# A change to a kernel

A Trainium2 kernel in raw Bass. Each change is traced through the code before it is run; then its result is given, and at the end why.

## The inputs

From the reference program:

~~~python
D_MODEL = 1024
BATCH = 1
SEQ = 1024
DEPTH = 1
HEAD_DIM = 64
NSA_HEADS = 8
NSA_KV_GROUPS = 2
NSA_HPG = NSA_HEADS // NSA_KV_GROUPS
FOX_HEADS = 8
CMP_LEN = 32
CMP_STRIDE = 16
SEL_LEN = 64
N_SEL = 16
WINDOW = 512
Q_BLOCK = 128
N_EXPERT_GROUPS = 4
EXPERTS_PER_GROUP = 8
N_EXPERTS = N_EXPERT_GROUPS * EXPERTS_PER_GROUP
EXPERT_TOP_K = 2
D_EXPERT = D_MODEL // 2
MOE_BLOCK = 128
NORM_EPS = 1e-6
NEG = -1e30
FORCE = 1e9
NSA_W = NSA_HEADS * HEAD_DIM
NSA_KV_W = NSA_KV_GROUPS * HEAD_DIM
FOX_W = FOX_HEADS * HEAD_DIM
IN_SIZES = (NSA_W, 6 * NSA_KV_W, 3 * NSA_HEADS, 3 * FOX_W, FOX_HEADS, 2 * D_MODEL)
D_IN = sum(IN_SIZES)
IN_SPLITS = tuple(int(v) for v in np.cumsum(IN_SIZES)[:-1])
kernel_name = "hybrid_nsa_fox_hmoe_block"
_drawn_inputs = setup_inputs
def setup_inputs(seed: int = 0) -> dict:
    key = jax.random.key(seed)
    ks = jax.random.split(key, 26)
    f32 = jnp.float32
    L = DEPTH
    nrm = lambda k, shape, fan: jax.random.normal(k, shape, f32) * fan ** -0.5
    gain = lambda k: 1.0 + 0.05 * jax.random.normal(k, (L, D_MODEL), f32)
    return {
        "x": jax.random.normal(ks[0], (BATCH, SEQ, D_MODEL), f32),
        "c": jax.random.normal(ks[1], (BATCH, D_MODEL), f32),
        "w_ada": 0.5 * nrm(ks[2], (L, D_MODEL, 6 * D_MODEL), D_MODEL),
        "b_ada": 0.02 * jax.random.normal(ks[3], (L, 6 * D_MODEL), f32),
        "g_pre_mix": gain(ks[4]),
        "g_post_mix": gain(ks[5]),
        "g_pre_ffn": gain(ks[6]),
        "g_post_ffn": gain(ks[7]),
        "w_in": nrm(ks[8], (L, D_MODEL, D_IN), D_MODEL),
        "b_forget": jax.random.uniform(ks[9], (L, FOX_HEADS), f32, 1.0, 6.0),
        "cmp_pe_k": 0.1 * jax.random.normal(ks[10], (L, CMP_LEN, HEAD_DIM), f32),
        "cmp_w1_k": nrm(ks[11], (L, CMP_LEN, HEAD_DIM, HEAD_DIM), CMP_LEN * HEAD_DIM),
        "cmp_w2_k": nrm(ks[12], (L, HEAD_DIM, HEAD_DIM), HEAD_DIM),
        "cmp_pe_v": 0.1 * jax.random.normal(ks[13], (L, CMP_LEN, HEAD_DIM), f32),
        "cmp_w1_v": nrm(ks[14], (L, CMP_LEN, HEAD_DIM, HEAD_DIM), CMP_LEN * HEAD_DIM),
        "cmp_w2_v": nrm(ks[15], (L, HEAD_DIM, HEAD_DIM), HEAD_DIM),
        "w_o_nsa": nrm(ks[16], (L, NSA_W, D_MODEL), NSA_W),
        "w_o_fox": nrm(ks[17], (L, FOX_W, D_MODEL), FOX_W),
        "w_out": nrm(ks[18], (L, D_MODEL, D_MODEL), D_MODEL),
        "w_router_group": nrm(ks[19], (L, D_MODEL, N_EXPERT_GROUPS), D_MODEL),
        "b_router_group": 0.01 * jax.random.normal(ks[20], (L, N_EXPERT_GROUPS), f32),
        "w_router_expert": nrm(ks[21], (L, D_MODEL, N_EXPERTS), D_MODEL),
        "b_router_expert": 0.01 * jax.random.normal(ks[22], (L, N_EXPERTS), f32),
        "w_exp_gate": nrm(ks[23], (L, N_EXPERTS, D_MODEL, D_EXPERT), D_MODEL),
        "w_exp_up": nrm(ks[24], (L, N_EXPERTS, D_MODEL, D_EXPERT), D_MODEL),
        "w_exp_down": nrm(ks[25], (L, N_EXPERTS, D_EXPERT, D_MODEL), D_EXPERT),
    }
def setup_inputs(seed=0):
    import zlib
    import numpy as np
    out = dict(_drawn_inputs(seed))
    spreads = {}
    factors = {'g_post_ffn': 4.124, 'cmp_pe_k': 5.979, 'b_router_group': 3.826, 'b_router_expert': 3.504}
    for name, (base, spread) in spreads.items():
        noise = np.random.default_rng([zlib.crc32(name.encode()), seed]).standard_normal(out[name].shape)
        drawn = base * np.exp(spread * noise) if base else spread * noise
        out[name] = __import__('jax').numpy.asarray(drawn.astype(out[name].dtype))
    for name, factor in factors.items():
        out[name] = (out[name] * factor).astype(out[name].dtype)
    return out
~~~

## The kernel

This version passes the check below. Parts that the changes do not touch are left out, as marked.

~~~python
from contextlib import ExitStack
import concourse.bass as bass
from concourse import mybir
ALU = mybir.AluOpType
ACT = mybir.ActivationFunctionType
AX = mybir.AxisListType
F32 = mybir.dt.float32
F32R = mybir.dt.float32r
I32 = mybir.dt.int32
U32 = mybir.dt.uint32
P = 128
S = 1024
D = 1024
NT = S // P
ND = D // P
HD = 64
NSA_HEADS, NSA_GROUPS, FOX_HEADS = 8, 2, 8
CMP_LEN, CMP_STRIDE = 32, 16
# ... lines 19 to 28 left out
C_GL = 1280
C_QB, C_KB, C_VB = 1304, 1816, 2328
C_F = 2840
C_MG = 2848
N_OVF = 2 * S // (P + 1)
N_COL = N_EXP + N_OVF + 1
Q_SLOTS = 2
class Chain:
    def __init__(self, eng, sem, base=0):
        self.eng, self.sem, self.base, self.n = eng, sem, base, 0
    def link(self, instruction):
        instruction.then_inc(self.sem, 1)
        self.n += 1
        self.eng.wait_ge(self.sem, self.base + self.n)
def allocator(nc, ctx):
    def sb(name, shape, dt=F32, side="left"):
        return ctx.enter_context(nc.sbuf_tensor(name, shape, dt, side=side))
    def ps(name, shape, dt=F32):
        return ctx.enter_context(nc.psum_tensor(name, shape, dt))
    def sem(name):
        return ctx.enter_context(nc.semaphore(name))
    return sb, ps, sem
class Constants:
    def __init__(self, sb):
        self.ident, self.ident_r = sb("ident", [P, P]), sb("ident_r", [P, P], F32R)
        self.ones, self.eps = sb("ones", [P, P]), sb("eps", [P, 1])
        self.csilu = sb("csilu", [P, ND])
def constants(nc, g, d):
    with ExitStack() as ctx:
        sb, ps, sem = allocator(nc, ctx)
# ... lines 59 to 63 left out
        loaded, made, turned, copied, exped, step = (
            sem(n) for n in ("c_loaded", "c_made", "c_turned", "c_copied", "c_exped", "c_step"))
        block = ctx.enter_context(nc.Block())
        @block.sync
        def _(sp):
            sp.dma_start(crow[:, :], d["c"].rearrange("a (k p) -> (a k) p", p=P)).then_inc(loaded, 16)
        @block.gpsimd
        def _(pool):
            pool.memset(g.ident[:, :], 0.0).then_inc(step, 1)
            pool.memset(g.ones[:, :], 1.0).then_inc(step, 1)
            pool.memset(g.eps[:, :], EPS).then_inc(step, 1)
            pool.wait_ge(step, 3)
            pool.affine_select(out=g.ident[:, :], in_=g.ident[:, :], compare_op=ALU.not_equal, fill=1.0,
                               base=0, pattern=[[-1, P]], channel_multiplier=1).then_inc(made, 1)
        @block.tensor
        def _(pe):
            pe.wait_ge(loaded, 16)
            pe.wait_ge(made, 1)
            pe.transpose(cps[:, :], crow[:, :], g.ident[0:ND, 0:ND]).then_inc(turned, 1)
        @block.scalar
        def _(act):
            act.wait_ge(turned, 1)
            act.activation(cexp[:, :], cps[:, :], ACT.Exp, scale=-1.0).then_inc(exped, 1)
        @block.vector
        def _(dve):
            dve.wait_ge(exped, 1)
            chain = Chain(dve, copied)
            chain.link(dve.tensor_copy(ccol[:, :], cps[:, :]))
# ... lines 92 to 133 stand in the diff
                        chain.link(dve.scalar_tensor_tensor(
# ... lines 135 to 202 stand in the diff
                                    tps[s][1][:, :].rearrange("p (k t) -> p k t", t=P)).then_inc(out_d, 1)
        @block.tensor
# ... lines 205 to 210 stand in the diff
                    pe.wait_ge(shifted, i + 1)
                    pe.wait_ge(out_a, i + 1)
                    pe.wait_ge(out_d, i + 1)
                    for k in range(ND):
# ... lines 215 to 226 stand in the diff
        fln = sb("f_ln", [P, NT, FOX_HEADS])
        gexp = sb("gate_exp", [P, NT, NG])
        fT = sb("f_turned", [FOX_HEADS, S])
# ... lines 230 to 245 stand in the diff
        @block.gpsimd
        def _(pool):
            pool.memset(valid[:, :], 1.0).then_inc(made, 1)
            pool.memset(zero[:, :], 0.0).then_inc(made, 1)
            pool.wait_ge(made, 2)
            pool.affine_select(out=valid[:, :], in_=valid[:, :], compare_op=ALU.is_ge, fill=0.0,
                               base=-(CMP_LEN - 1), pattern=[[0, 1]], channel_multiplier=1).then_inc(made, 1)
        @block.tensor
        def _(pe):
            pe.wait_ge(loaded, 48)
            for i in range(NT):
                for k in range(ND):
# ... lines 258 to 263 stand in the diff
            last.then_inc(turned, 1)
        @block.scalar
        def _(act):
            act.wait_ge(multiplied, 1)
            act.activation(gexp[:, :, :], logits[:, :, 0:NG], ACT.Exp, scale=-1.0).then_inc(aexp, 1)
            act.wait_ge(step, 3)
# ... lines 270 to 275 stand in the diff
            dve.wait_ge(aexp, 1)
            chain = Chain(dve, step)
            chain.link(dve.tensor_tensor(f[:, :, :], logits[:, :, NG:],
                                         bf[:, :].unsqueeze(1).to_broadcast([P, NT, FOX_HEADS]), ALU.add))
            chain.link(dve.tensor_scalar(fneg[:, :, :], f[:, :, :], -1.0, None, ALU.mult))
            chain.link(dve.tensor_tensor(fneg[:, :, :], f[:, :, :], fneg[:, :, :], ALU.min))
            chain.link(dve.tensor_scalar_add(gexp[:, :, :], gexp[:, :, :], 1.0))
            chain.link(dve.reciprocal(gates[:, :, :], gexp[:, :, :]))
            dve.wait_ge(aexp, 3)
            chain.link(dve.tensor_scalar(f[:, :, :], f[:, :, :], 0.0, None, ALU.min))
            chain.link(dve.tensor_tensor(fln[:, :, :], f[:, :, :], fln[:, :, :], ALU.subtract))
            dve.wait_ge(made, 3)
            cmp_gates = gates[:, 0, :].rearrange("p (h b) -> p h b", b=3)[:, :, 0]
            chain.link(dve.tensor_scalar(cmp_gates, cmp_gates, valid[:, 0:1], None, ALU.mult))
            dve.wait_ge(turned, 1)
            dve.tensor_tensor_scan(fT[:, 0:512], fps[0][:, :], zero[:, 0:512], 0.0, ALU.add, ALU.add
                                   ).then_inc(turned, 1)
            dve.wait_ge(turned, 2)
            dve.tensor_tensor_scan(fT[:, 512:S], fps[1][:, :], zero[:, 512:S], fT[:, 511:512], ALU.add, ALU.add
                                   ).then_inc(step, 1)
CR_SCORE = 2
CR_TURN = 6
# ... lines 298 to 302 left out
class Unit:
    def __init__(self, h, i, k0, nk, br, first):
        self.h, self.i, self.k0, self.nk, self.br, self.first = h, i, k0, nk, br, first
# ... lines 306 to 310 left out
class AttentionBuffers:
    def __init__(self, nc, ctx, tag):
        sb, ps, sem = allocator(nc, ctx)
        self.tag, self.counts = tag, {}
        self.S = [ps(f"{tag}_S{s}", [P, S]) for s in range(2)]
# ... lines 316 to 327 left out
        self.probs, self.turned = sem(f"{tag}_probs"), sem(f"{tag}_turned")
# ... lines 329 to 333 left out
        self.w_loaded, self.cleared = sem(f"{tag}_w_loaded"), sem(f"{tag}_cleared")
def in_register(eng, a, value):
    if eng.engine not in a.counts:
# ... lines 337 to 339 left out
def attend_pe(pe, g, a, units, t, operands):
    N, C = len(units), n_chunks(units)
    before = [n_chunks(units[:n]) for n in range(N + 1)]
# ... lines 343 to 345 left out
        q, ks, _, mask = operands(u)
# ... lines 347 to 384 left out
    for half in range(2):
# ... lines 386 to 389 left out
def attend_act(act, a, units, t):
    N, C = len(units), n_chunks(units)
    before = [n_chunks(units[:n]) for n in range(N + 1)]
    u0, c0, h0 = t * N, t * (C + Y_CHUNKS), t * C
    def exps(n):
# ... lines 395 to 398 left out
        act.activation(x, x, ACT.Exp, bias=a.low[:, n % 4:n % 4 + 1], scale=-1.0,
                       accum_out=a.rsum[:, n % 4:n % 4 + 1]).then_inc(a.probs, 1)
# ... lines 401 to 414 left out
def attend_dve(dve, a, units, t, bias_of, gated, yT):
    N, C = len(units), n_chunks(units)
    before = [n_chunks(units[:n]) for n in range(N + 1)]
    u0, c0, h0 = t * N, t * (C + Y_CHUNKS), t * C
    def add_bias(n):
# ... lines 420 to 422 left out
        count = in_register(dve, a, c0 + (chunks + CR_TURN))
        dve.wait_ge(a.score_read, CR_SCORE)
        dve.wait_ge(a.turned, count)
        dve.tensor_tensor_reduce(out=a.X[n % 2][:, 0:u.nk], in0=a.S[n % 2][:, 0:u.nk], in1=bias_of(u),
                                 scale=1.0, scalar=3e38, op0=ALU.add, op1=ALU.min,
                                 accum_out=a.low[:, n % 4:n % 4 + 1]).then_inc(a.score_read, 1)
# ... lines 429 to 474 left out
    for half in range(2):
# ... lines 476 to 478 left out
def attend_pool(pool, a, units, t, gate_of):
    N = len(units)
    u0 = t * N
    def guard(n):
        c = slice(n % 4, n % 4 + 1)
        count = in_register(pool, a, u0 + n + 1)
# ... lines 485 to 498 left out
    for half in range(2):
# ... lines 500 to 509 left out
LOW, HIGH = slice(0, HD), slice(HD, P)
# ... lines 511 to 514 left out
    for h, part in enumerate((LOW, HIGH)):
        last = dve.scalar_tensor_tensor(out=q[h][HIGH, :], in0=ps[part, :], scalar=NEG_SCALE,
                                        in1=q[h][LOW, :].bitcast(F32), op0=ALU.mult, op1=ALU.subtract)
    return last
def keys_act(act, ps, k_hi):
    for h, part in enumerate((LOW, HIGH)):
        act.activation(k_hi[h][LOW, :], ps[part, :], ACT.Copy)
        last = act.activation(k_hi[h][HIGH, :], ps[part, :], ACT.Copy)
    return last
def keys_dve(dve, ps, k_hi, k_lo):
    for h, part in enumerate((LOW, HIGH)):
        dve.tensor_tensor(k_lo[h][LOW, :], ps[part, :], k_hi[h][LOW, :].bitcast(F32), ALU.subtract)
        last = dve.tensor_tensor(k_lo[h][HIGH, :], ps[part, :], k_hi[h][LOW, :].bitcast(F32), ALU.subtract)
# ... lines 528 to 533 left out
def fox(nc, g, d, hT, yT, fsum_dram, y_dram):
    units = [Unit(h=h, i=i, k0=0, nk=(i + 1) * P, br=0, first=True) for h in range(2) for i in range(NT)]
    N = len(units)
    PAIRS = FOX_HEADS // 2
    with ExitStack() as ctx:
        sb, ps, sem = allocator(nc, ctx)
# ... lines 540 to 550 left out
        block = ctx.enter_context(nc.Block())
        @block.sync
        def _(sp):
# ... lines 554 to 563 left out
            for j in range(N_COL - N_EXP):
                sp.dma_start(y_dram[(N_EXP + j) * P:(N_EXP + j + 1) * P, :], zero[:, :]).then_inc(blanked, 16)
# ... lines 566 to 570 left out
        def _(pe):
            pe.wait_ge(masked, 4)
            with pe.Fori(0, PAIRS) as t:
                pe.wait_ge(a.score_read, t * N + CR_SCORE)
                pe.wait_ge(a.w_loaded, t * 48 + 48)
                project_columns(pe, a, 0, wq, hT)
                project_columns(pe, a, 1, wk, hT)
                pe.wait_ge(a.proj_d, t * 3 + 2)
                project_rows(pe, a, 0, wv, hT)
                pe.wait_ge(a.proj_d, t * 3 + 4)
                attend_pe(pe, g, a, units, t, operands)
        @block.scalar
        def _(act):
            with act.Fori(0, PAIRS) as t:
                act.wait_ge(a.proj_done, t * 3 + 1)
                queries_act(act, a.S[0], q).then_inc(a.proj_a, 1)
                act.wait_ge(a.proj_done, t * 3 + 2)
                keys_act(act, a.S[1], k_hi).then_inc(a.proj_a, 1)
                act.wait_ge(a.proj_done, t * 3 + 3)
                values_act(act, a.S[0], v).then_inc(a.proj_a, 1)
                attend_act(act, a, units, t)
        @block.gpsimd
        def _(pool):
            pool.sem_inc(a.sum_used, CR_FAC)
            pool.memset(mask_f[:, :], 0.0).then_inc(masked, 1)
            pool.memset(zero[:, :], 0.0).then_inc(blank, 1)
            pool.wait_ge(masked, 1)
            pool.affine_select(out=mask_f[:, :], in_=mask_f[:, :], compare_op=ALU.is_ge, fill=2.0 ** 99, base=0,
                               pattern=[[-1, P]], channel_multiplier=1).then_inc(masked, 1)
            with pool.Fori(0, PAIRS) as t:
                attend_pool(pool, a, units, t, None)
        @block.vector
        def _(dve):
# ... lines 604 to 607 left out
            dve.sem_inc(a.turned, CR_TURN)
# ... lines 609 to 611 left out
            dve.tensor_copy(mask[:, :], mask_f[:, :]).then_inc(masked, 1)
            dve.tensor_copy(g.ident_r[:, :], g.ident[:, :]).then_inc(masked, 1)
            with dve.Fori(0, PAIRS) as t:
                dve.wait_ge(a.proj_a, t * 3 + 1)
                queries_dve(dve, a.S[0], q).then_inc(a.proj_d, 1)
                dve.wait_ge(a.proj_a, t * 3 + 2)
                keys_dve(dve, a.S[1], k_hi, k_lo).then_inc(a.proj_d, 1)
                dve.wait_ge(a.proj_a, t * 3 + 3)
# ... lines 620 to 663 stand in the diff
        for i in range(NT):
            k0 = max(0, i * P - WINDOW)
            units += [Unit(h=h, i=i, br=CMP, k0=0, nk=HD, first=True),
                      Unit(h=h, i=i, br=SEL, k0=0, nk=(i + 1) * P, first=False),
                      Unit(h=h, i=i, br=WIN, k0=k0, nk=(i + 1) * P - k0, first=False)]
    N = len(units)
    W_CMP = NT * HD
    W_WIN = WINDOW + P
    X_SEL, X_WIN, X_CMP = 0, S, S + W_WIN
    W_TAB = S + W_WIN + W_CMP
    PPG = NSA_HEADS // NSA_GROUPS // 2
    G_TILES = 3 + PPG
# ... lines 676 to 685 stand in the diff
        k_hi = [sb(f"nsa_kh{b}", [P, S], F32R) for b in range(2)]
        k_lo = [sb(f"nsa_kl{b}", [P, S], F32R) for b in range(2)]
        v = sb("nsa_v", [P, NT * 2, P], F32R)
        kvc = sb("nsa_kvc", [P, S])
        hid = sb("cmp_hid", [P, N_CMP])
        cube = sb("cmp_cube", [P, N_CMP])
        act_out = sb("cmp_exp", [P, N_CMP])
        hidT = sb("cmp_hidT", [P, HD])
# ... lines 694 to 696 left out
        dist = room[:, 0:W_TAB]
        bias = room[:, W_TAB:3 * W_TAB].rearrange("p (h n) -> p h n", h=2)
        pair_gates = sb("pair_gates", [P, NT, 6])
        w_group, cmp_pe, cmp_act, cmp_dve, tables, made = (
            sem(n) for n in ("nsa_w_group", "cmp_pe", "cmp_act", "cmp_dve", "tables", "dist_made"))
        C_DVE, C_ACT, C_PE = 9, 4, 2
        block = ctx.enter_context(nc.Block())
        @block.sync
        def _(sp):
            with sp.Fori(0, NSA_GROUPS) as grp:
                sp.wait_ge(a.proj_d, grp * G_TILES + 1)
                for w, half, c in ((wc, LOW, C_KCMP), (wc, HIGH, C_VCMP), (wk, LOW, C_KSLC), (wk, HIGH, C_KWIN),
                                   (wv, LOW, C_VSLC), (wv, HIGH, C_VWIN)):
                    sp.dma_start(w[:, :, half], d["w_in"][0, :, bass.ds(grp * HD + c, HD)].rearrange("(k p) n -> p k n", p=P)
                                 ).then_inc(w_group, 16)
                with sp.Fori(0, PPG) as pr:
                    t = grp * PPG + pr
                    sp.wait_ge(a.proj_d, grp * G_TILES + pr * 4 + 1)
                    sp.dma_start(wq[:, :, :], d["w_in"][0, :, bass.ds(t * P + C_QA, P)].rearrange("(k p) n -> p k n", p=P)
                                 ).then_inc(a.w_loaded, 16)
        def operands(u):
            tile = slice(u.i * P, (u.i + 1) * P)
# ... lines 719 to 732 left out
        def _(pe):
            with pe.Fori(0, NSA_GROUPS) as grp:
# ... lines 735 to 748 left out
                pe.matmul(a.O[1][0:HD, HD:P], hidT[:, :], w2[:, HIGH], start=True, stop=True).then_inc(cmp_pe, 1)
# ... lines 750 to 759 left out
        def _(act):
            with act.Fori(0, NSA_GROUPS) as grp:
                act.wait_ge(a.proj_done, grp * G_TILES + 1)
                act.activation(kvc[:, 0:512], a.S[0][:, 0:512], ACT.Copy).then_inc(a.proj_a, 1)
# ... lines 764 to 768 left out
                act.activation(act_out[:, :], cube[:, :], ACT.Exp, scale=-GELU_B).then_inc(cmp_act, 1)
# ... lines 770 to 779 left out
        def _(pool):
# ... lines 781 to 798 left out
            with pool.Fori(0, NSA_GROUPS) as grp:
                with pool.Fori(0, PPG) as pr:
                    t = grp * PPG + pr
                    count = in_register(pool, a, t * N + CR_SCORE)
# ... lines 803 to 808 left out
                    count = in_register(pool, a, t * 4 + 3)
# ... lines 810 to 854 left out
def merge(nc, g, d, hT, yaT, ybT, mixT, mod, w_out, w_out_loaded):
    NY = yaT.shape[1]
    W_ADA, CREDIT = 256, 2 * ND
    with ExitStack() as ctx:
        sb, ps, sem = allocator(nc, ctx)
# ... lines 860 to 863 left out
        w_ada = [sb(f"mg_wada{h}", [P, ND, W_ADA]) for h in range(2)]
        bank = [[ps(f"mg_ps{h}{m}", [P, 512]) for m in range(4)] for h in range(2)]
        loaded = [sem(f"mg_loaded{s}") for s in range(2)]
        ada_loaded = [sem(f"mg_ada_loaded{h}") for h in range(2)]
        weighed = sem("mg_weighed")
        multiplied, exped, plus1, step, used, mixed = (
            sem(n) for n in ("mg_multiplied", "mg_exped", "mg_plus1", "mg_step", "mg_used", "mg_mixed"))
        block = ctx.enter_context(nc.Block())
# ... lines 872 to 910 left out
        def _(act):
            with act.Fori(0, ND) as c:
                for h in range(2):
                    n = c * 2 + h
                    act.wait_ge(multiplied, n + 5)
                    act.wait_ge(used, n + 1)
                    act.activation(e[h][:, 0, :], bank[h][0][:, :], ACT.Exp, scale=-1.0)
                    act.activation(e[h][:, 1, :], bank[h][1][:, :], ACT.Exp, scale=-1.0).then_inc(exped, 1)
        @block.vector
        def _(dve):
            dve.sem_inc(used, 2)
            dve.sem_inc(weighed, CREDIT)
            with dve.Fori(0, ND) as c:
                for h in range(2):
# ... lines 925 to 933 left out
                    part = mod[:, bass.ds(n * W_ADA, W_ADA)]
# ... lines 935 to 940 left out
        def _(pool):
            pool.sem_inc(mixed, 2)
            with pool.Fori(0, ND) as c:
                for h in range(2):
                    pool.wait_ge(used, c * 2 + h + 3)
                    pool.tensor_tensor(mixT[:, bass.ds(c, 1), halves[h]], prod[h][:, 0, :].unsqueeze(1),
                                       prod[h][:, 1, :].unsqueeze(1), ALU.add).then_inc(mixed, 1)
def project_out(nc, g, d, mixT, mod, w, w_out_loaded, x1, logits, h2_dram, expert_weights):
    GT_M, SH_F, SC_F, GT_F = (slice(i * D, (i + 1) * D) for i in range(4))
    NL = N_GRP + N_EXP
    with ExitStack() as ctx:
        sb, ps, sem = allocator(nc, ctx)
        b_ada = sb("b_ada_sb", [P, 4 * D])
        wr = sb("w_router", [P, ND, NL])
        br = sb("b_router", [P, NL])
        gain = sb("gains", [P, D])
        mt = [sb(f"mt{s}", [P, ND, P]) for s in range(2)]
        x = [sb(f"xo{s}", [P, D]) for s in range(2)]
        scaled = [sb(f"scaled{s}", [P, D]) for s in range(2)]
        h2 = [sb(f"h2{s}", [P, D]) for s in range(2)]
        h2T = sb("h2T", [P, ND, P])
        ms = [sb(f"oms{s}", [P, 2]) for s in range(2)]
        rstd = [sb(f"orstd{s}", [P, 2]) for s in range(2)]
        junk = b_ada[:, 0:D]
# ... lines 965 to 968 left out
        b_loaded, summed, added = (sem(f"o_{n}") for n in ("b_loaded", "summed", "added"))
        x_loaded = [sem(f"o_x_loaded{s}") for s in range(2)]
        stored = [sem(f"o_stored{s}") for s in range(2)]
        w_loaded, gains, gain_used, staged, mixed, astep, dstep, shifted, turned, out_a, out_d, routed, logit = (
# ... lines 973 to 975 left out
        block = ctx.enter_context(nc.Block())
# ... lines 977 to 986 left out
        def _(sp):
# ... lines 988 to 996 left out
            def load(i, s):
                sp.wait_ge(dstep, i * D_STEPS + 3)
                sp.dma_start(x[s][:, :], d["x"][0, bass.ds(i * P, P), :]).then_inc(x_loaded[s], 16)
# ... lines 1000 to 1039 left out
        def _(act):
# ... lines 1041 to 1043 left out
            def norms(i, s):
# ... lines 1045 to 1050 left out
                chain.link(act.activation(junk[:, :], x1[:, bass.ds(i, 1), :].rearrange("p a n -> p (a n)"), ACT.Square,
                                          scale=D ** -0.5, accum_out=ms[s][:, 1:2]))
# ... lines 1053 to 1060 left out
        def _(pool):
            with pool.Fori(0, NT // 2) as r:
                for s in range(2):
                    i = r * 2 + s
                    pool.wait_ge(dstep, i * D_STEPS + (CREDIT + 5))
                    pool.tensor_tensor(h2[s][:, :], h2[s][:, :], mod[:, SH_F], ALU.add).then_inc(shifted, 1)
        @block.vector
        def _(dve):
# ... lines 1069 to 1075 left out
            with dve.Fori(0, 4 * D // 512) as n:
                part = mod[:, bass.ds(n * 512, 512)]
# ... lines 1078 to 1108 left out
def route(nc, g, logits, rows, weights, ids, overflow):
    with ExitStack() as ctx:
        sb, ps, sem = allocator(nc, ctx)
# ... lines 1112 to 1131 left out
        both = sb("both", [P, NT, E])
        before = sb("before_me", [P, P])
# ... lines 1134 to 1153 left out
        R = ps("rank_ps", [P, NT * E])
        C = ps("count_ps", [P, E])
        ID = ps("ids_ps", [P, N_COL])
        made, step, ranked, aexp = (sem(f"r_{n}") for n in ("made", "step", "ranked", "aexp"))
        counted = {}
        block = ctx.enter_context(nc.Block())
# ... lines 1160 to 1257 left out
        def _(act):
            act.wait_ge(step, counted["gsub"])
            act.activation(gsub[:, :, :], gsub[:, :, :], ACT.Exp).then_inc(aexp, 1)
            act.wait_ge(step, counted["diff"])
            act.activation(diff[:, :], diff[:, :], ACT.Exp).then_inc(aexp, 1)
        @block.tensor
        def _(pe):
            pe.wait_ge(step, counted["prefix"])
            pe.wait_ge(made, 11)
            pe.matmul(R[:, :], before[:, :], both[:, :, :].rearrange("p t e -> p (t e)"), start=True, stop=False)
            pe.matmul(R[:, :], g.ones[:, :], prefix[:, 0:NT, :].rearrange("p t e -> p (t e)"), start=False, stop=True)
            pe.matmul(C[:, :], g.ones[:, :], prefix[:, NT, :], start=True, stop=True).then_inc(ranked, 1)
            pe.wait_ge(step, counted["slots"])
            for n in range(T2):
                last = pe.matmul(ID[:, :], at_slot[:, n, :], at_block[:, n, :], start=(n == 0), stop=(n == T2 - 1))
            last.then_inc(ranked, 1)
# ... lines 1274 to 1289 left out
class ExpertWeights:
    def __init__(self, sb, sem, room):
        KD = D_EXP // P
        self.gate, self.up = [], []
        self.add_slot(sb)
        self.down = [room[:, s * KD * D:(s + 1) * KD * D].rearrange("p (k n) -> p k n", n=D) for s in range(2)]
        self.gu_loaded = [sem(f"e_gu_loaded{s}") for s in range(2)]
        self.d_loaded = [sem(f"e_d_loaded{s}") for s in range(2)]
# ... lines 1298 to 1307 left out
def experts(nc, g, d, w, ids, overflow, h2_dram, y_dram):
    KD = D_EXP // P
    with ExitStack() as ctx:
        sb, ps, sem = allocator(nc, ctx)
# ... lines 1312 to 1326 left out
        x_loaded = [sem(f"e_x_loaded{s}") for s in range(2)]
        y_stored = [sem(f"e_y_stored{s}") for s in range(2)]
        (copied, x_turned, x_out_a, x_out_d, gate_done, gu_done, exped, step, a_turned, a_out, down_done, y_out) = (
            sem(f"e_{n}") for n in ("copied", "x_turned", "x_out_a", "x_out_d", "gate_done", "gu_done", "exped",
                                    "step", "a_turned", "a_out", "down_done", "y_out"))
        block = ctx.enter_context(nc.Block())
# ... lines 1333 to 1360 left out
        def _(pool):
            count = pool.alloc_register("e_count")
# ... lines 1363 to 1527 left out
def combine(nc, g, d, rows, weights, x1, mod, y_dram, out):
    GT_F = slice(3 * D, 4 * D)
    with ExitStack() as ctx:
        sb, ps, sem = allocator(nc, ctx)
# ... lines 1532 to 1534 left out
        total = [sb(f"c_sum{s}", [P, D]) for s in range(2)]
        ms = [sb(f"c_ms{s}", [P, 1]) for s in range(2)]
        rstd = [sb(f"c_rstd{s}", [P, 1]) for s in range(2)]
        junk = sb("c_junk", [P, D])
        loaded = [sem(f"c_loaded{s}") for s in range(2)]
        stored = [sem(f"c_stored{s}") for s in range(2)]
        copied, step, astep, weighed = (sem(f"c_{n}") for n in ("copied", "step", "astep", "weighed"))
        D_STEPS, CREDIT = 5, 10
        block = ctx.enter_context(nc.Block())
        @block.gpsimd
        def _(pool):
            count = pool.alloc_register("c_count")
            with pool.Fori(0, NT // 2) as r:
                for s in range(2):
                    i = r * 2 + s
                    pool.reg_mov(count, i * D_STEPS + 2)
                    pool.wait_ge(step, count)
                    pool.tensor_copy(wk[s][:, :], weights[:, :, bass.ds(i, 1)].rearrange("p k a -> p (k a)")
                                     ).then_inc(weighed, 1)
                    for k in range(2):
                        pool.tensor_copy(idx[s][k][:, :], rows[:, k, bass.ds(i, 1)]).then_inc(copied, 1)
                    pool.reg_mov(count, i * 2 + 2)
                    for k in range(2):
                        pool.wait_ge(step, CREDIT)
                        pool.wait_ge(copied, count)
                        pool.indirect_dma_start(out=yk[s][k][:, :], out_offset=None, in_=y_dram,
                                                in_offset=bass.IndirectOffsetOnAxis(ap=idx[s][k][:, :], axis=0)
                                                ).then_inc(loaded[s], 16)
        @block.vector
        def _(dve):
            dve.sem_inc(step, CREDIT)
            with dve.Fori(0, NT // 2) as r:
                for s in range(2):
                    i = r * 2 + s
                    chain = Chain(dve, step, i * D_STEPS + CREDIT)
                    dve.wait_ge(loaded[s], r * 32 + 32)
                    dve.wait_ge(weighed, i + 1)
                    dve.wait_ge(stored[s], r * 16 + 16)
# ... lines 1573 to 1579 left out
                    chain.link(dve.tensor_tensor(total[s][:, :], total[s][:, :],
                                                 x1[:, bass.ds(i, 1), :].rearrange("p a n -> p (a n)"), ALU.add))
        @block.scalar
        def _(act):
            with act.Fori(0, NT // 2) as r:
                for s in range(2):
                    i = r * 2 + s
                    chain = Chain(act, astep, i * 2)
                    act.wait_ge(step, i * D_STEPS + (CREDIT + 2))
                    chain.link(act.activation(junk[:, :], total[s][:, :], ACT.Square, scale=D ** -0.5, accum_out=ms[s][:, :]))
                    chain.link(act.activation(ms[s][:, :], ms[s][:, :], ACT.Sqrt, bias=g.eps[:, :]))
        @block.sync
        def _(sp):
            for s in range(2):
                sp.sem_inc(stored[s], 16)
            with sp.Fori(0, NT // 2) as r:
                for s in range(2):
                    i = r * 2 + s
                    sp.wait_ge(step, i * D_STEPS + (CREDIT + 5))
                    sp.dma_start(out[0, bass.ds(i * P, P), :], total[s][:, :]).then_inc(stored[s], 16)
            for s in range(2):
                sp.wait_ge(stored[s], (NT // 2 + 1) * 16)
def decoder_block(nc, d, out):
    fsum_dram = nc.dram_tensor("fsum", [FOX_HEADS, S], F32).ap()
    h2_dram = nc.dram_tensor("h2_rows", [S, D], F32).ap()
    y_dram = nc.dram_tensor("expert_rows", [N_COL * P, D], F32).ap()
    with ExitStack() as ctx:
        sb, _, sem = allocator(nc, ctx)
        g = Constants(sb)
        room = sb("room", [P, ND * S])
        mixT = room[:, :].rearrange("p (k t) -> p k t", t=S)
        constants(nc, g, d)
        with ExitStack() as mixers:
            msb, _, _ = allocator(nc, mixers)
            hT = msb("hT", [P, ND, S])
# ... lines 1615 to 1626 stand in the diff
            w_out_loaded = sem("w_out_loaded")
            merge(nc, g, d, hT, yaT, ybT, mixT, mod, w_out, w_out_loaded)
        x1 = sb("x1", [P, NT, D])
        expert_weights = ExpertWeights(sb, sem, room)
        logits = sb("logits", [P, NT, N_GRP + N_EXP])
        rows, weights = sb("rows", [P, 2, NT], U32), sb("weights", [P, 2, NT])
        ids = sb("ids", [P, N_COL], U32)
        overflow = sb("overflow", [P, 2 + N_OVF], I32)
        project_out(nc, g, d, mixT, mod, w_out, w_out_loaded, x1, logits, h2_dram, expert_weights)
        late.close()
        route(nc, g, logits, rows, weights, ids, overflow)
        experts(nc, g, d, expert_weights, ids, overflow, h2_dram, y_dram)
        combine(nc, g, d, rows, weights, x1, mod, y_dram, out)
_INS = ['x', 'c', 'w_ada', 'b_ada', 'g_pre_mix', 'g_post_mix', 'g_pre_ffn', 'g_post_ffn', 'w_in', 'b_forget',
        'cmp_pe_k', 'cmp_w1_k', 'cmp_w2_k', 'cmp_pe_v', 'cmp_w1_v', 'cmp_w2_v', 'w_o_nsa', 'w_o_fox', 'w_out',
# ... lines 1642 to 1659 left out
~~~

## The check

Each version is built for the chip and then run in the instruction-level simulator with its race detector on. The run must end, and the outputs must be finite and agree with the reference within bounds. A version can fail by a data race, a semaphore race, a deadlock, NaN or inf, wrong values, a read of memory that it has not written, or a refusal by the build. The simulator fills memory that was never written with NaN and refuses most reads of bytes that still belong to an earlier tile.

## Change 1, to the kernel above

~~~diff
--- before.py
+++ after.py
@@ -92,42 +92,107 @@
             chain.link(dve.tensor_scalar_add(cden[:, :], cexp[:, :], 1.0))
             chain.link(dve.reciprocal(cexp[:, :], cden[:, :]))
             dve.tensor_tensor(g.csilu[:, :], ccol[:, :], cexp[:, :], ALU.mult).then_inc(copied, 1)
-def modulation(nc, g, d, first, count, out):
+class Early:
+    def __init__(self, sb, sem):
+        self.w_small = sb("w_small", [P, ND, 3 * NSA_HEADS + FOX_HEADS], side="right")
+        self.b_forget = sb("b_forget_all", [P, FOX_HEADS], side="right")
+        self.w1 = sb("cmp_w1", [P, CMP_LEN, P], side="right")
+        self.w2 = sb("cmp_w2", [P, P], side="right")
+        self.pe_rows = sb("pe_rows", [CMP_LEN, P], side="right")
+        self.pec = sb("cmp_pec", [P, 1], side="right")
+        self.small_loaded, self.cmp_loaded, self.cleared = sem("small_loaded"), sem("cmp_loaded"), sem("cmp_cleared")
+    def load(self, eng, d):
+        NG = 3 * NSA_HEADS
+        for part, c, n in ((slice(0, NG), C_GL, NG), (slice(NG, NG + FOX_HEADS), C_F, FOX_HEADS)):
+            eng.dma_start(self.w_small[:, :, part], d["w_in"][0, :, c:c + n].rearrange("(k p) n -> p k n", p=P)
+                          ).then_inc(self.small_loaded, 16)
+        eng.dma_start(self.b_forget[:, :], d["b_forget"][0:1, :].to_broadcast([P, FOX_HEADS])
+                      ).then_inc(self.small_loaded, 16)
+        for part, x, y, z in ((LOW, d["cmp_w1_k"], d["cmp_w2_k"], d["cmp_pe_k"]),
+                              (HIGH, d["cmp_w1_v"], d["cmp_w2_v"], d["cmp_pe_v"])):
+            eng.dma_start(self.w1[part, :, part], x[0].rearrange("l d e -> d l e")).then_inc(self.cmp_loaded, 16)
+            eng.dma_start(self.w2[part, part], y[0]).then_inc(self.cmp_loaded, 16)
+            eng.dma_start(self.pe_rows[:, part], z[0]).then_inc(self.cmp_loaded, 16)
+    def clear(self, pool):
+        for w in (self.w1[LOW, :, HIGH], self.w1[HIGH, :, LOW], self.w2[LOW, HIGH], self.w2[HIGH, LOW]):
+            pool.memset(w, 0.0).then_inc(self.cleared, 1)
+def normalise_input(nc, g, d, hT, early, room):
     W = 512
+    CHUNKS = 2 * D // W
     with ExitStack() as ctx:
         sb, ps, sem = allocator(nc, ctx)
-        wada = [sb(f"wada{s}_{first}", [P, ND, W]) for s in range(2)]
-        bias = [sb(f"bada{s}_{first}", [P, W]) for s in range(2)]
-        part = [sb(f"mpart{s}_{first}", [P, W]) for s in range(2)]
-        total = [ps(f"mtotal{s}_{first}", [P, W]) for s in range(2)]
-        loaded = [sem(f"m_loaded{s}_{first}") for s in range(2)]
-        step, summed, free = (sem(f"{n}_{first}") for n in ("m_step", "m_summed", "m_free"))
+        wada = [sb(f"wada{s}", [P, ND, W]) for s in range(2)]
+        bias = sb("bada", [P, 2 * D])
+        part = [sb(f"mpart{s}", [P, W]) for s in range(2)]
+        mod = sb("mod_mix", [P, 2 * D])
+        gain = sb("gain_pre", [P, D])
+        scale = sb("scale_mix", [P, D])
+        x = room[:, :].rearrange("p (t n) -> p t n", n=D)
+        h = [sb(f"ht{s}", [P, D]) for s in range(2)]
+        junk = sb("junk", [P, D])
+        ms = sb("ms", [P, NT])
+        rstd = sb("rstd", [P, NT])
+        rstd_i = [sb(f"rstd_i{s}", [P, 1]) for s in range(2)]
+        total = [ps(f"mtotal{s}", [P, W]) for s in range(2)]
+        tps = [[ps(f"tps{s}{b}", [P, 512]) for b in range(2)] for s in range(2)]
+        loaded = [sem(f"m_loaded{s}") for s in range(2)]
+        x_loaded = [sem(f"n_x_loaded{s}") for s in range(2)]
+        step, summed, free = (sem(n) for n in ("m_step", "m_summed", "m_free"))
+        vectors, squared, rooted, pstep, scaled, shifted, turned, out_a, out_d = (
+            sem(n) for n in ("n_vectors", "n_squared", "n_rooted", "n_pstep", "n_scaled", "n_shifted",
+                             "n_turned", "n_out_a", "n_out_d"))
         STEPS = ND + 1
         block = ctx.enter_context(nc.Block())
         @block.sync
         def _(sp):
-            with sp.Fori(0, count // 2) as r:
+            with sp.Fori(0, CHUNKS // 2) as r:
                 for s in range(2):
                     n = r * 2 + s
                     sp.wait_ge(free, n + 1)
-                    sp.dma_start(wada[s][:, :, :], d["w_ada"][0, :, bass.ds(n * W + first * W, W)]
+                    sp.dma_start(wada[s][:, :, :], d["w_ada"][0, :, bass.ds(n * W, W)]
                                  .rearrange("(k p) n -> p k n", p=P)).then_inc(loaded[s], 16)
-                    sp.dma_start(bias[s][:, :], d["b_ada"][0:1, bass.ds(n * W + first * W, W)]
-                                 .to_broadcast([P, W])).then_inc(loaded[s], 16)
-        @block.tensor
-        def _(pe):
-            with pe.Fori(0, count // 2) as r:
-                for s in range(2):
-                    n = r * 2 + s
-                    pe.wait_ge(step, n * STEPS + ND)
-                    pe.matmul(total[s][:, :], g.ones[:, :], part[s][:, :], start=True, stop=True).then_inc(summed, 1)
+            early.load(sp, d)
+        @block.scalar
+        def _(act):
+            for half in range(2):
+                t = slice(half * NT // 2, (half + 1) * NT // 2)
+                act.dma_start(x[:, t, :], d["x"][0].rearrange("(t p) n -> p t n", p=P)[:, t, :]
+                              ).then_inc(x_loaded[half], 16)
+            act.dma_start(bias[:, :], d["b_ada"][0:1, 0:2 * D].to_broadcast([P, 2 * D])).then_inc(vectors, 16)
+            act.dma_start(gain[:, :], d["g_pre_mix"][0:1, :].to_broadcast([P, D])).then_inc(vectors, 16)
+            act.sem_inc(squared, 1)
+            for half in range(2):
+                act.wait_ge(x_loaded[half], 16)
+                with act.Fori(0, NT // 2) as t:
+                    i = t + half * NT // 2
+                    act.wait_ge(squared, i + 1)
+                    act.activation(junk[:, :], x[:, bass.ds(i, 1), :].rearrange("p a n -> p (a n)"), ACT.Square,
+                                   scale=D ** -0.5, accum_out=ms[:, bass.ds(i, 1)]).then_inc(squared, 1)
+            act.wait_ge(squared, NT + 1)
+            act.activation(ms[:, :], ms[:, :], ACT.Sqrt, bias=g.eps[:, :]).then_inc(rooted, 1)
+            with act.Fori(0, NT // 2) as r:
+                for s in range(2):
+                    i = r * 2 + s
+                    act.wait_ge(turned, i + 1)
+                    act.activation(hT[:, 0:4, bass.ds(i * P, P)],
+                                   tps[s][0][:, :].rearrange("p (k t) -> p k t", t=P), ACT.Copy).then_inc(out_a, 1)
+        @block.gpsimd
+        def _(pool):
+            early.clear(pool)
+            pool.wait_ge(early.cleared, 4)
+            with pool.Fori(0, NT // 2) as r:
+                for s in range(2):
+                    i = r * 2 + s
+                    pool.wait_ge(scaled, i + 3)
+                    pool.tensor_tensor(h[s][:, :], h[s][:, :], mod[:, 0:D], ALU.add).then_inc(shifted, 1)
         @block.vector
         def _(dve):
             dve.sem_inc(free, 2)
-            with dve.Fori(0, count // 2) as r:
+            dve.wait_ge(vectors, 32)
+            with dve.Fori(0, CHUNKS // 2) as r:
                 for s in range(2):
                     n = r * 2 + s
-                    dve.wait_ge(loaded[s], r * 32 + 32)
+                    dve.wait_ge(loaded[s], r * 16 + 16)
                     chain = Chain(dve, step, n * STEPS)
                     chain.link(dve.tensor_scalar(part[s][:, :], wada[s][:, 0, :], g.csilu[:, 0:1], None, ALU.mult))
                     for k in range(1, ND):
@@ -135,68 +200,23 @@
                             out=part[s][:, :], in0=wada[s][:, k, :], scalar=g.csilu[:, k:k + 1],
                             in1=part[s][:, :], op0=ALU.mult, op1=ALU.add))
                     dve.wait_ge(summed, n + 1)
-                    chain.link(dve.tensor_tensor(out[:, bass.ds(n * W, W)], total[s][:, :], bias[s][:, :], ALU.add))
+                    chain.link(dve.tensor_tensor(mod[:, bass.ds(n * W, W)], total[s][:, :],
+                                                 bias[:, bass.ds(n * W, W)], ALU.add))
                     dve.sem_inc(free, 1)
-def normalise_input(nc, g, d, mod, hT):
-    with ExitStack() as ctx:
-        sb, ps, sem = allocator(nc, ctx)
-        gain = sb("gain_pre", [P, D])
-        scale = sb("scale_mix", [P, D])
-        x = [sb(f"xt{s}", [P, D]) for s in range(2)]
-        h = [sb(f"ht{s}", [P, D]) for s in range(2)]
-        junk = sb("junk", [P, D])
-        ms = [sb(f"ms{s}", [P, 1]) for s in range(2)]
-        rstd = [sb(f"rstd{s}", [P, 1]) for s in range(2)]
-        tps = [[ps(f"tps{s}{b}", [P, 512]) for b in range(2)] for s in range(2)]
-        loaded = [sem(f"n_loaded{s}") for s in range(2)]
-        gained, squared, pstep, scaled, shifted, turned, out_a, out_d = (
-            sem(n) for n in ("n_gained", "n_squared", "n_pstep", "n_scaled", "n_shifted",
-                             "n_turned", "n_out_a", "n_out_d"))
-        block = ctx.enter_context(nc.Block())
-        @block.sync
-        def _(sp):
-            sp.dma_start(gain[:, :], d["g_pre_mix"][0:1, :].to_broadcast([P, D])).then_inc(gained, 16)
-            with sp.Fori(0, NT // 2) as r:
-                for s in range(2):
-                    i = r * 2 + s
-                    sp.wait_ge(scaled, i + 1)
-                    sp.dma_start(x[s][:, :], d["x"][0, bass.ds(i * P, P), :]).then_inc(loaded[s], 16)
-        @block.scalar
-        def _(act):
-            with act.Fori(0, NT // 2) as r:
-                for s in range(2):
-                    i = r * 2 + s
-                    act.wait_ge(loaded[s], r * 16 + 16)
-                    act.wait_ge(scaled, i + 1)
-                    act.activation(junk[:, :], x[s][:, :], ACT.Square, scale=D ** -0.5,
-                                   accum_out=ms[s][:, :]).then_inc(squared, 1)
-                    act.wait_ge(squared, i * 2 + 1)
-                    act.activation(ms[s][:, :], ms[s][:, :], ACT.Sqrt, bias=g.eps[:, :]).then_inc(squared, 1)
-                    act.wait_ge(turned, i + 1)
-                    act.activation(hT[:, 0:4, bass.ds(i * P, P)],
-                                   tps[s][0][:, :].rearrange("p (k t) -> p k t", t=P), ACT.Copy).then_inc(out_a, 1)
-        @block.gpsimd
-        def _(pool):
-            with pool.Fori(0, NT // 2) as r:
-                for s in range(2):
-                    i = r * 2 + s
-                    pool.wait_ge(scaled, i + 3)
-                    pool.tensor_tensor(h[s][:, :], h[s][:, :], mod[:, 0:D], ALU.add).then_inc(shifted, 1)
-        @block.vector
-        def _(dve):
-            dve.wait_ge(gained, 16)
             dve.scalar_tensor_tensor(out=scale[:, :], in0=mod[:, D:2 * D], scalar=1.0, in1=gain[:, :],
                                      op0=ALU.add, op1=ALU.mult).then_inc(scaled, 1)
-            dve.wait_ge(scaled, 1)
-            dve.sem_inc(scaled, 1)
+            dve.wait_ge(rooted, 1)
+            dve.reciprocal(rstd[:, :], ms[:, :]).then_inc(scaled, 1)
+            dve.wait_ge(scaled, 2)
             with dve.Fori(0, NT // 2) as r:
                 for s in range(2):
                     i = r * 2 + s
-                    dve.wait_ge(squared, i * 2 + 2)
-                    dve.reciprocal(rstd[s][:, :], ms[s][:, :]).then_inc(pstep, 1)
+                    dve.wait_ge(scaled, i + 1)
+                    dve.tensor_copy(rstd_i[s][:, :], rstd[:, bass.ds(i, 1)]).then_inc(pstep, 1)
                     dve.wait_ge(pstep, i + 1)
                     dve.wait_ge(out_d, i + 1)
-                    dve.scalar_tensor_tensor(out=h[s][:, :], in0=x[s][:, :], scalar=rstd[s][:, :], in1=scale[:, :],
+                    dve.scalar_tensor_tensor(out=h[s][:, :], in0=x[:, bass.ds(i, 1), :].rearrange("p a n -> p (a n)"),
+                                             scalar=rstd_i[s][:, :], in1=scale[:, :],
                                              op0=ALU.mult, op1=ALU.mult).then_inc(scaled, 1)
                     dve.wait_ge(turned, i + 1)
                     dve.tensor_copy(hT[:, 4:8, bass.ds(i * P, P)],
@@ -205,6 +225,11 @@
         def _(pe):
             pe.sem_inc(out_d, 2)
             pe.sem_inc(out_a, 2)
+            with pe.Fori(0, CHUNKS // 2) as r:
+                for s in range(2):
+                    n = r * 2 + s
+                    pe.wait_ge(step, n * STEPS + ND)
+                    pe.matmul(total[s][:, :], g.ones[:, :], part[s][:, :], start=True, stop=True).then_inc(summed, 1)
             with pe.Fori(0, NT // 2) as r:
                 for s in range(2):
                     i = r * 2 + s
@@ -215,12 +240,14 @@
                         last = pe.transpose(tps[s][k // 4][:, (k % 4) * P:(k % 4 + 1) * P],
                                             h[s][:, k * P:(k + 1) * P], g.ident[:, :])
                     last.then_inc(turned, 1)
-def gates_and_forget(nc, g, d, hT, gates, fsum_dram):
+def gates_and_forget(nc, g, hT, early, gates, fsum_dram):
     NG = 3 * NSA_HEADS
     with ExitStack() as ctx:
         sb, ps, sem = allocator(nc, ctx)
-        w = sb("w_small", [P, ND, NG + FOX_HEADS])
-        bf = sb("b_forget_all", [P, FOX_HEADS])
+        w, bf, loaded = early.w_small, early.b_forget, early.small_loaded
+        pe_cols = sb("pe_cols", [P, CMP_LEN])
+        pe_ps = ps("pe_ps", [P, CMP_LEN])
+        pec_ps = ps("pec_ps", [P, 1])
         zero = sb("zero_f", [FOX_HEADS, S])
         f = sb("f_logit", [P, NT, FOX_HEADS])
         fneg = sb("f_neg", [P, NT, FOX_HEADS])
@@ -230,16 +257,11 @@
         valid = sb("cmp_valid", [P, 1])
         logits = ps("small_logits", [P, NT, NG + FOX_HEADS])
         fps = [ps(f"fps{b}", [FOX_HEADS, 512]) for b in range(2)]
-        loaded, made, multiplied, aexp, step, turned, stored = (
-            sem(n) for n in ("g_loaded", "g_made", "g_multiplied", "g_exp", "g_step", "g_turned", "g_stored"))
+        cmp_step, made, multiplied, aexp, step, turned, stored = (
+            sem(n) for n in ("g_cmp_step", "g_made", "g_multiplied", "g_exp", "g_step", "g_turned", "g_stored"))
         block = ctx.enter_context(nc.Block())
         @block.sync
         def _(sp):
-            sp.dma_start(w[:, :, 0:NG], d["w_in"][0, :, C_GL:C_GL + NG].rearrange("(k p) n -> p k n", p=P)
-                         ).then_inc(loaded, 16)
-            sp.dma_start(w[:, :, NG:], d["w_in"][0, :, C_F:C_F + FOX_HEADS].rearrange("(k p) n -> p k n", p=P)
-                         ).then_inc(loaded, 16)
-            sp.dma_start(bf[:, :], d["b_forget"][0:1, :].to_broadcast([P, FOX_HEADS])).then_inc(loaded, 16)
             sp.wait_ge(step, 9)
             sp.dma_start(fsum_dram, fT[:, :]).then_inc(stored, 16)
             sp.wait_ge(stored, 16)
@@ -258,6 +280,13 @@
                     last = pe.matmul(logits[:, i, :], hT[:, k, i * P:(i + 1) * P], w[:, k, :],
                                      start=(k == 0), stop=(k == ND - 1))
             last.then_inc(multiplied, 1)
+            pe.wait_ge(early.cmp_loaded, 96)
+            pe.wait_ge(early.cleared, 4)
+            pe.transpose(pe_ps[:, :], early.pe_rows[:, :], g.ident[0:CMP_LEN, 0:CMP_LEN]).then_inc(cmp_step, 1)
+            pe.wait_ge(cmp_step, 2)
+            for l in range(CMP_LEN):
+                last = pe.matmul(pec_ps[:, :], early.w1[:, l, :], pe_cols[:, l:l + 1], start=(l == 0), stop=(l == CMP_LEN - 1))
+            last.then_inc(cmp_step, 1)
             pe.wait_ge(step, 7)
             for i in range(NT):
                 last = pe.transpose(fps[i // 4][:, (i % 4) * P:(i % 4 + 1) * P], fln[:, i, :], g.ident[:, :])
@@ -270,6 +299,10 @@
             act.activation(fln[:, :, :], fneg[:, :, :], ACT.Exp).then_inc(aexp, 1)
             act.wait_ge(aexp, 2)
             act.activation(fln[:, :, :], fln[:, :, :], ACT.Ln, bias=1.0).then_inc(aexp, 1)
+            act.wait_ge(cmp_step, 1)
+            act.activation(pe_cols[:, :], pe_ps[:, :], ACT.Copy).then_inc(cmp_step, 1)
+            act.wait_ge(cmp_step, 3)
+            act.activation(early.pec[:, :], pec_ps[:, :], ACT.Copy).then_inc(cmp_step, 1)
         @block.vector
         def _(dve):
             dve.wait_ge(loaded, 48)
@@ -620,44 +653,7 @@
                 values_dve(dve, a.S[0], v).then_inc(a.proj_d, 1)
                 dve.wait_ge(decayed, t * 32 + 32)
                 attend_dve(dve, a, units, t, lambda u: decay[:, u.h, 0:u.nk], False, yT)
-def compression_constants(nc, g, d, w1, w2, pec):
-    with ExitStack() as ctx:
-        sb, ps, sem = allocator(nc, ctx)
-        pe_rows = sb("pe_rows", [CMP_LEN, P])
-        pe_cols = sb("pe_cols", [P, CMP_LEN])
-        pe_ps = ps("pe_ps", [P, CMP_LEN])
-        pec_ps = ps("pec_ps", [P, 1])
-        cleared, loaded, multiplied, copied = (
-            sem(n) for n in ("k_cleared", "k_loaded", "k_multiplied", "k_copied"))
-        block = ctx.enter_context(nc.Block())
-        @block.gpsimd
-        def _(pool):
-            pool.memset(w1[LOW, :, HIGH], 0.0).then_inc(cleared, 1)
-            pool.memset(w1[HIGH, :, LOW], 0.0).then_inc(cleared, 1)
-            pool.memset(w2[LOW, HIGH], 0.0).then_inc(cleared, 1)
-            pool.memset(w2[HIGH, LOW], 0.0).then_inc(cleared, 1)
-        @block.sync
-        def _(sp):
-            for part, x, y, z in ((LOW, d["cmp_w1_k"], d["cmp_w2_k"], d["cmp_pe_k"]), (HIGH, d["cmp_w1_v"], d["cmp_w2_v"], d["cmp_pe_v"])):
-                sp.dma_start(w1[part, :, part], x[0].rearrange("l d e -> d l e")).then_inc(loaded, 16)
-                sp.dma_start(w2[part, part], y[0]).then_inc(loaded, 16)
-                sp.dma_start(pe_rows[:, part], z[0]).then_inc(loaded, 16)
-        @block.tensor
-        def _(pe):
-            pe.wait_ge(loaded, 96)
-            pe.wait_ge(cleared, 4)
-            pe.transpose(pe_ps[:, :], pe_rows[:, :], g.ident[0:CMP_LEN, 0:CMP_LEN]).then_inc(multiplied, 1)
-            pe.wait_ge(copied, 1)
-            for l in range(CMP_LEN):
-                last = pe.matmul(pec_ps[:, :], w1[:, l, :], pe_cols[:, l:l + 1], start=(l == 0), stop=(l == CMP_LEN - 1))
-            last.then_inc(multiplied, 1)
-        @block.vector
-        def _(dve):
-            dve.wait_ge(multiplied, 1)
-            dve.tensor_copy(pe_cols[:, :], pe_ps[:, :]).then_inc(copied, 1)
-            dve.wait_ge(multiplied, 2)
-            dve.tensor_copy(pec[:, :], pec_ps[:, :]).then_inc(copied, 1)
-def nsa(nc, g, d, hT, yT, gates, room):
+def nsa(nc, g, d, early, hT, yT, gates, room):
     CMP, SEL, WIN = range(3)
     units = []
     for h in range(2):
@@ -676,10 +672,7 @@
     GELU_A, GELU_B = 0.044715, 2 * (2 / 3.141592653589793) ** 0.5
     with ExitStack() as ctx:
         sb, ps, sem = allocator(nc, ctx)
-        w1 = sb("cmp_w1", [P, CMP_LEN, P])
-        w2 = sb("cmp_w2", [P, P])
-        pec = sb("cmp_pec", [P, 1])
-        compression_constants(nc, g, d, w1, w2, pec)
+        w1, w2, pec = early.w1, early.w2, early.pec
         a = AttentionBuffers(nc, ctx, "nsa")
         wq, wk, wv, wc = (sb(f"nsa_w{n}", [P, ND, P]) for n in "qkvc")
         q = [sb(f"nsa_q{h}", [P, S], F32R) for h in range(2)]
@@ -1615,12 +1608,11 @@
             yaT, ybT = msb("yaT", [P, NSA_HEADS * HD // P, S]), msb("ybT", [P, FOX_HEADS * HD // P, S])
             gates = msb("gates", [P, NT, 3 * NSA_HEADS])
             with ExitStack() as first:
-                mod = allocator(nc, first)[0]("mod_mix", [P, 2 * D])
-                modulation(nc, g, d, 0, 4, mod)
-                normalise_input(nc, g, d, mod, hT)
-            gates_and_forget(nc, g, d, hT, gates, fsum_dram)
-            fox(nc, g, d, hT, ybT, fsum_dram, y_dram)
-            nsa(nc, g, d, hT, yaT, gates, room)
+                early = Early(allocator(nc, first)[0], sem)
+                normalise_input(nc, g, d, hT, early, room)
+                gates_and_forget(nc, g, hT, early, gates, fsum_dram)
+                fox(nc, g, d, hT, ybT, fsum_dram, y_dram)
+                nsa(nc, g, d, early, hT, yaT, gates, room)
             mod = sb("mod_ffn", [P, 4 * D], side="right")
             late = ctx.enter_context(ExitStack())
             w_out = allocator(nc, late)[0]("w_out_sb", [P, ND, D], side="right")
~~~

### Trace

1. Hunks in order.
- Hunk 1: new `Early` (right-side `w_small`, `b_forget`, `w1`, `w2`, `pe_rows`, `pec`; semaphores `small_loaded`, `cmp_loaded`, `cleared`). `modulation` is merged into `normalise_input`. `x` is a view of `room`; `ms` and `rstd` are [P, 8]; `rstd_i`, `vectors`, `rooted` are new.
- Hunk 2: DVE writes `mod` from a whole `bias`; one reciprocal for all tiles; a copy into `rstd_i[s]`.
- Hunk 3: the `total[s]` matmuls come ahead of the PE transposes.
- Hunks 4 to 7: `gates_and_forget` gains `pe_cols`, `pe_ps`, `pec_ps`, `cmp_step`, the PE transpose and matmuls, two ACT copies; its loads go.
- Hunks 8 to 10: `compression_constants` is removed; `nsa` uses `early`; `first` lasts through `nsa`.

2. Modulation loop, CHUNKS = 4, STEPS = 9. `free` starts at 2. SP loads n = 0, 1 at once; n = 2 waits `free >= 3`, given after the last link of chunk 0, so `wada[0]` is fully read. One DMA per trip: `loaded[s]` is 16 at r = 0 and 32 at r = 1, matching `r * 16 + 16`. PE waits `step >= 8, 17, 26, 35`, the eighth link of each chunk. `total[0]` at n = 2 is rewritten after `step >= 26`, past its read at link 9. `dve.wait_ge(vectors, 32)` is the full count of two DMAs and covers `bias` and `gain`. The `scale` op follows the wait `step >= 36` inside `link`. Closed.

3. Squares. `act.sem_inc(squared, 1)` gives 1. i = 0 waits 1, ends at 2; i = 4 first waits `x_loaded[1] >= 16`, then 5; i = 7 waits 8, ends at 9; Sqrt waits `NT + 1` = 9. Each `junk` rewrite is behind the previous completion. Each `x_loaded` carries one DMA. All 8 columns of `ms` are written before the Sqrt. The `accum_out` at `bass.ds(i, 1)` is a new form, an fp32 SBUF output at an element-aligned offset; whether the builder takes a register offset there, the Trainium skill does not say.

4. `scaled`. `scale` gives 1, `reciprocal` (after `rooted >= 1`) gives 2, then `wait_ge(scaled, 2)`. Trip i's scalar_tensor_tensor gives i + 3. Is `rstd_i[s]` overwritten while still read? Trip i waits `scaled >= i + 1`, which is (i - 2) + 3, the last reader of that slot: i = 2 waits 3, i = 7 waits 8. All increments come from DVE, and the first wait is at 2. Pool waits i + 3, and `mod[:, 0:D]` lies before it through DVE's chain. DVE's read of `x` is ordered by `x_loaded`, ACT, `rooted`.

5. `h` and `tps`. `out_d` and `out_a` start at 2 from PE, ahead of its first loop. DVE at i = 2 waits `out_d >= 3`, its own copy of tile 0, which followed `turned >= 1`; so PE has read `h[0]`. PE at i waits `shifted`, `out_a`, `out_d` at i + 1. ACT reads `tps[s][0]`, DVE `tps[s][1]`: separate tensors of 2 KiB each. ACT reaches its copy loop with no wait on DVE, so no cycle. PSUM: 2 + 4 = 6 banks of 8.

6. `early.load` and `early.clear`. The memsets touch the off-diagonal quarters, the DMAs the diagonal ones: no shared bytes. Pool waits `cleared >= 4`. No engine waits for the nine DMAs inside this block. The readers wait later: `loaded >= 48` on PE and DVE (3 DMAs), `cmp_loaded >= 96` on PE (6 DMAs); both are full counts, on semaphores owned by `decoder_block`'s `sem`. Do the DMAs land on reused bytes? `early` is allocated on the right side while `mod_ffn` and `w_out` come after `first` closes, by which time both counts were waited. `w2` is first read in `nsa`, by PE, which waited 96.

7. `cmp_step` by hand. PE transpose: 1. ACT waits 1, copies `pe_ps` to `pe_cols`: 2. PE waits 2, last matmul: 3. ACT waits 3, copies to `pec`: 4. Each increment follows a wait on the one before, so every value has one source. The last increment is waited by nobody; `pec` is read in a later block, and the removed code ended the same shape of chain at a block end. The ordering rests on block exit, whose lines are not printed.

8. Cycle in `gates_and_forget`? ACT's `wait_ge(cmp_step, 1)` comes after the Ln increment (`aexp` = 3). DVE needs `aexp >= 3` to reach `step` 7, which does not need PE's new work. PE waits `cmp_step >= 2` from ACT, which needs `multiplied` and `step >= 3`; DVE gives 3 after `aexp >= 1`. No cycle. The ACT copies write `pe_cols` and `pec` only, nothing shared with the Exp and Ln neighbours.

9. PSUM there. `pe_ps` is 128 B, `pec_ps` 4 B, `logits` 8 × 32 × 4 = 1024 B, `fps` 2 × 2048 B per partition. Could they share a bank? If packed, PE's transpose into `pe_ps`, issued just after `multiplied`, would overlap ACT's read of `logits[:, :, 0:NG]` with no semaphore between: a bank conflict by the Trainium skill's "PSUM — Partial Sum Buffer". With one bank per tensor it is 5 of 8 banks and clean. Packing would also place `logits` at byte 132; the allocator's rule is not printed, so this stays possible, not shown.

10. SBUF per partition, limit about 208 KiB by "SBUF — State Buffer". Persistent: constants 1.6, `room` 32, `hT` 32, `yaT` + `ybT` 32, `gates` 0.75: 98.3 KiB. `early`: `w1` 16, `w_small` 1, `w2` 0.5, `pe_rows` 0.5, small rest: 18.1. `normalise_input`: `wada` 32, `bias` 8, `part` 4, `mod` 8, `gain` 4, `scale` 4, `h` 8, `junk` 4: 72.1. Total 188.5 KiB, fits. `nsa` grows by about 1.5 KiB, as `w1`, `w2`, `pec` were already counted. `fox` grows by 18.1 KiB; its buffers are left out. `nsa` held `w1` beside four 4 KiB weights, q, k_hi, k_lo, v and `kvc`; `fox` has three weights, a `decay` of at least [P, 2, S] = 8 KiB and `zero`. The total cannot be formed.

11. `room` reuse. `x` fills 8 × 1024 × 4 B = 32 KiB, all of `room`. `nsa`'s `dist` and `bias` views and `mixT` use it in later blocks under the same tensor, so no foreign-tile read arises. The column ranges of `w_ada` (0 to 2047) and `b_ada` equal the old call with `first` = 0, count 4; the arithmetic is unchanged.

12. Weighing. No fault is certain on the printed lines. Possible, in order of meeting: a build refusal for SBUF in `fox` or for the register-offset `accum_out`; a bank conflict if small PSUM tensors are packed. The riskiest new access is PE's read of `early.w1` and `pe_rows`, loaded a block earlier, closed by `pe.wait_ge(early.cmp_loaded, 96)` and `pe.wait_ge(early.cleared, 4)`. The forecast is a pass.

Verdict before the run: it passes the check (chance of passing: 66 in 100).

### Result

The version passed the check.

## Why change 1 passed

A near version failed with a data race:

~~~text
RaceCondition: Serialization hazard (Pool instruction with Q7 core 0 writing SBUF partitions 64-79 then Pool instruction with Q7 core 4 writing SBUF partitions 64-79): the earlier instruction is Pool instruction #13 and engine Pool is only synchronized with Pool instructions through #9 when the current instruction issues; two Q7 cores both reading, or both writing, the same 16 SBUF partitions at the same time can corrupt data and hang the Pool engine (seen on trn2 hardware). Make the Pool engine wait for the earlier instruction's completion before it issues the current one.
Earlier instruction:
[cut]
~~~

From that version to this one:

~~~diff
--- before.py
+++ after.py
@@ -180,4 +180,5 @@
         def _(pool):
             early.clear(pool)
+            pool.wait_ge(early.cleared, 4)
             with pool.Fori(0, NT // 2) as r:
                 for s in range(2):
~~~

The exposed place is Pool's queue in `normalise_input`. The change puts the four memsets of `early.clear(pool)` ahead of the loop whose `pool.tensor_tensor(h[s][:, :], ...)` writes all 128 partitions. In the version before the change these memsets stood alone on Pool in `compression_constants`, and nothing followed them in that block.

The deciding rule comes from the message: two Q7 cores must not both write, or both read, the same 16 SBUF partitions at once, so Pool must wait for the earlier instruction. It concerns partitions, not bytes. The message names core 0 and then core 4 writing partitions 64-79. That is likely a memset of `w1[HIGH, :, LOW]` or `w2[HIGH, LOW]`, which start at partition 64, followed by the first add into `h[0]`. The loop's `pool.wait_ge(scaled, i + 3)` counts only DVE work. `pool.wait_ge(early.cleared, 4)` closes the gap, since 4 is all four memsets.

The Trainium skill's "GPSIMD Engine Reference" agrees that consecutive Pool instructions are no barrier between cores. The message says that such harm was seen on trn2 hardware; the check here ran only the simulator.

The trace in hindsight. Step 6 names the deciding line, "Pool waits `cleared >= 4`", but gives no reason for it. It clears the memsets by "no shared bytes", while the hazard is per 16 partitions, against the later add into `h`. Step 12 therefore ranks PE's read of `early.w1` as the riskiest access instead.

The pass settles that `fox` fits in SBUF and that the register-offset `accum_out` builds. It also shows that the simulator reported no PSUM bank conflict in `gates_and_forget`. Steps 7 (block exit), 9 (allocator) and 10 (`fox` buffers, whose sizes were only partly known) rested on lines that are not printed.

To carry over. When Pool instructions on a partition range such as 64-127 are moved ahead of full-width Pool instructions, check that Pool itself waits for their completion count, even where the tensors share no bytes. A wait on another engine's semaphore does not by itself cover them.
